# A change to a kernel

A Trainium2 kernel in raw Bass. Each change is traced through the code before it is run; then its result is given, and at the end why.

## The inputs

From the reference program:

~~~python
D_MODEL = 1024
BATCH = 1
SEQ = 512
DEPTH = 2
GRID_W = 64
CTX_LEN = 256
D_MIX = D_MODEL
BRANCH_W = D_MIX // 2
A_HEADS = 8
A_QK = BRANCH_W // (2 * A_HEADS)
A_V = 2 * A_QK
CONV_W = 3
C_HEADS = 8
C_HEAD_DIM = BRANCH_W // C_HEADS
NA_KH = 8
NA_KW = 16
D_GROUPS = 8
D_GROUP_W = BRANCH_W // D_GROUPS
Q_BLOCK = 128
ROPE_BASE = 10000.0
EPS = 1e-6
N_EVEN = (DEPTH + 1) // 2
N_ODD = DEPTH // 2
EVEN_IN = 8 * BRANCH_W
ODD_IN = 6 * BRANCH_W
DEPTH_2 = 1
SSD_HEADS = 8
SSD_HEAD_DIM = 64
SSD_D = SSD_HEADS * SSD_HEAD_DIM
SSD_GROUPS = 2
SSD_STATE = 128
SSD_CONV = 4
SSD_CHUNK = 128
SSD_CONV_DIM = SSD_D + 2 * SSD_GROUPS * SSD_STATE
SSD_COLS = SSD_D + SSD_CONV_DIM + SSD_HEADS
RWKV_HEADS = 8
RWKV_HEAD_DIM = 64
RWKV_D = RWKV_HEADS * RWKV_HEAD_DIM
DECAY_LORA = 64
AAA_LORA = 64
GATE_LORA = 128
RWKV_COLS = 3 * RWKV_D + DECAY_LORA + AAA_LORA + GATE_LORA
RWKV_GN_EPS = 64e-5
D_MIX_2 = SSD_D + RWKV_D
D_IN = SSD_COLS + RWKV_COLS
D_FF = 2816
FFN_CONV = 3
NORM_EPS = 1e-6
def setup_inputs(seed=0):
    out = dict(first_inputs(seed))
    for name, value in second_inputs(seed + 1).items():
        if name != "x":
            out[name + "_2"] = value
    return out
def setup_inputs(seed=0):
    import zlib
    import numpy as np
    out = dict(_drawn_inputs(seed))
    spreads = {}
    factors = {'lam_a': 8.0,
     'rpb_c': 6.343,
     'ssd_conv_b_2': 3.525,
     'ssd_d_2': 3.027,
     'rwkv_w2_2': 8.0,
     'rwkv_a0_2': 4.118,
     'rwkv_k_k_2': 3.667,
     'rwkv_k_a_2': 2.803,
     'rwkv_ln_w_2': 3.634,
     'rwkv_ln_b_2': 8.0,
     'ffn_conv_b_2': 3.793}
    for name, (base, spread) in spreads.items():
        noise = np.random.default_rng([zlib.crc32(name.encode()), seed]).standard_normal(out[name].shape)
        drawn = base * np.exp(spread * noise) if base else spread * noise
        out[name] = __import__('jax').numpy.asarray(drawn.astype(out[name].dtype))
    for name, factor in factors.items():
        out[name] = (out[name] * factor).astype(out[name].dtype)
    return out
~~~

## The kernel

This version passes the check below. Parts that the changes do not touch are left out, as marked.

~~~python
from contextlib import ExitStack
import concourse.bass as bass
import numpy as np
from concourse import mybir
F32 = mybir.dt.float32
F32R = mybir.dt.float32r
ALU = mybir.AluOpType
ACT = mybir.ActivationFunctionType
AX = mybir.AxisListType
P = 128
D = 1024
KD = D // P
S = 512
L = 256
TX = S // P
TC = L // P
NT = TX + TC
ST = S + L
# ... lines 19 to 26 left out
C_HEADS = 8
C_HD = 64
GRID_W = 64
ROWS = S // GRID_W
NA_KW = 16
BIAS_SLOTS = 2 * ROWS - 2
# ... lines 33 to 40 left out
    def __init__(self, eng, sem, base=0):
        self.eng, self.sem, self.base, self.n = eng, sem, base, 0
# ... lines 43 to 49 left out
class Env:
# ... lines 51 to 54 left out
    def semaphore(self, name):
# ... lines 56 to 64 left out
def bank(env, b, width=BANK, at=0):
    return env.PS[:, b * BANK + at : b * BANK + at + width]
CW = 256
PASSES = ((0, 0), (0, 1), (1, 0))
class Ring:
    def __init__(self, env, name, source, chunks, ahead=False):
        self.env, self.nc, self.source, self.chunks = env, env.nc, source, chunks
        self.hi_done, self.lo_done = env.semaphore(name + "_hi_done"), env.semaphore(name + "_lo_done")
# ... lines 73 to 93 left out
    def prefetch_next(self, sp, source, counted=False):
# ... lines 95 to 99 left out
    def hi(self, act, i, s, freed=None):
# ... lines 101 to 103 left out
        self.nc.scalar.copy(self.env.parts[s][:, 0], self.env.raw[s][:]).then_inc(self.hi_done, 1)
    def lo(self, pool, c, s):
        pool.wait_ge(self.hi_done, c + 1)
        env = self.env
        self.nc.gpsimd.tensor_tensor(env.parts[s][:, 1], env.raw[s][:], env.parts[s][:, 0].bitcast(F32), ALU.subtract).then_inc(
            self.lo_done, 1)
# ... lines 110 to 116 left out
        env = self.env
# ... lines 118 to 126 left out
        env = self.env
# ... lines 128 to 136 left out
def stage_norm(env, name, streams, xs, tmp, ring, loads=()):
    nc = env.nc
    tiles = sum(s[1] for s in streams)
    with ExitStack() as ctx:
        sem = lambda n: env.semaphore(f"{name}_{n}")
        ss = ctx.enter_context(nc.sbuf_tensor(f"{name}_ss", [P, tiles], F32))
        squares, mean_ready, root_ready, scaled, dve_step = sem("squares"), sem("mean"), sem("root"), sem("scaled"), sem("step")
        turned, read, hi_done = sem("turned"), sem("read"), sem("hi_done")
        lo_even, lo_odd = sem("lo_even"), sem("lo_odd")
        each = [(x, t, t0 + t) for x, n, t0, _g, _s in streams for t in range(n)]
        half = each[: tiles // 2], each[tiles // 2 :]
        jobs = [(s, k) for k in range(KD) for s in streams]
# ... lines 149 to 152 left out
        with nc.Block() as block:
# ... lines 154 to 158 left out
            def _(act):
# ... lines 160 to 165 left out
                for j, ((x, n, t0, _g, _s), k) in enumerate(jobs):
                    act.wait_ge(read, j + 1)
                    nc.scalar.copy(env.tok[:, 0, k, t0 * P : (t0 + n) * P], tmp[:, j % 4, 0 : n * P]).then_inc(hi_done, 1)
            @block.gpsimd
            def _(pool):
                for s in range(2):
                    ring.lo(pool, s, s)
                for j in range(0, len(jobs), 2):
                    pool.wait_ge(hi_done, j + 1)
                    nc.gpsimd.tensor_tensor(*lo_operands(j), ALU.subtract).then_inc(lo_even, 1)
            @block.vector
            def _(dve):
# ... lines 178 to 183 left out
                nc.vector.tensor_scalar(ss[:], ss[:], 1.0 / D, EPS, ALU.mult, ALU.add).then_inc(mean_ready, 1)
# ... lines 185 to 189 left out
                def lo(j):
                    dve.wait_ge(hi_done, j + 1)
                    nc.vector.tensor_tensor(*lo_operands(j), ALU.subtract).then_inc(lo_odd, 1)
                for j, ((x, n, t0, gain, shift), k) in enumerate(jobs):
                    dve.wait_ge(turned, j + 1)
                    if j >= 4:
                        dve.wait_ge(lo_odd if j % 2 else lo_even, (j - 4) // 2 + 1)
# ... lines 197 to 214 left out
def stage_out(env, name, streams, mix, source, Y, following):
    nc = env.nc
    jobs = [(x, t, t0 + t, gate) for x, n, t0, gate in streams for t in range(n)]
# ... lines 218 to 221 left out
    with ExitStack() as ctx:
        sem = lambda n: env.semaphore(f"{name}_{n}")
        sb = lambda n, shape: ctx.enter_context(nc.sbuf_tensor(f"{name}_{n}", shape, F32))
        ss, total, junk = sb("ss", [P, tiles, NC]), sb("total", [P, tiles, 1]), sb("junk", [P, CW])
        hi_done, lo_done, product, read, squared = sem("mix_hi"), sem("mix_lo"), sem("product"), sem("read"), sem("squared")
        mean_ready, root_ready, step, gated = sem("mean"), sem("root"), sem("step"), sem("gated")
        ring = Ring(env, name, source, NC)
        with nc.Block() as block:
# ... lines 230 to 241 left out
            def _(act):
                ring.hi(act, 0, 0)
                for k in range(KD):
                    nc.scalar.copy(env.tok[:, 0, k, :], mix[k]).then_inc(hi_done, 1)
                    if k == 3:
                        ring.hi(act, 0, 1)
                for n, (c, t) in enumerate(units):
# ... lines 249 to 257 left out
            def _(pe):
# ... lines 259 to 265 left out
                for n, (c, t) in enumerate(units):
# ... lines 267 to 274 left out
            def _(dve):
                st = Steps(dve, step)
                for k in range(KD):
                    dve.wait_ge(hi_done, k + 1)
                    nc.vector.tensor_tensor(env.tok[:, 1, k, :], mix[k], env.tok[:, 0, k, :].bitcast(F32), ALU.subtract).then_inc(lo_done, 1)
                for n, (c, t) in enumerate(units):
# ... lines 281 to 283 left out
                st.link(nc.vector.tensor_reduce(total[:], ss[:], AX.X, ALU.add))
                nc.vector.tensor_scalar(total[:, :, 0], total[:, :, 0], 1.0 / D, EPS, ALU.mult, ALU.add).then_inc(mean_ready, 1)
# ... lines 286 to 288 left out
                for x, t, at, _g in jobs:
# ... lines 290 to 292 left out
MOD_FIRST, MOD_LATE, MW = 8, 16, CW // 4
def mod_product(env, b, cond, slot):
    for k in range(KD):
        for j in range(4):
            m = env.nc.tensor.matmul(
                env.PS[32 * j : 32 * (j + 1), b * BANK : b * BANK + MW], cond[:, k, :], slot[:, k, j * MW : (j + 1) * MW],
                start=k == 0, stop=k == KD - 1)
    return m
def mod_columns(env, b, mod_row, chunks):
    halves = env.ident[:].rearrange("p (k x) -> p k x", x=2 * 32)
    for i, n in enumerate(chunks):
        for h in range(2):
            out = env.PS[h * MW : (h + 1) * MW, b * BANK + 4 * i : b * BANK + 4 * (i + 1)].rearrange("p (k r) -> p k r", r=2)
            m = env.nc.tensor.matmul(out, mod_row[:, n * MW : (n + 1) * MW], halves[:, :, 32 * h : 32 * h + 2], start=True, stop=True)
    return m
def mod_rows(env, b, mod_row, first, r):
    for i in range(2):
        out = bank(env, b + i).rearrange("p (c j x) -> p c j x", c=2, j=4)
        rows = mod_row[:, (first + 2 * i) * MW : (first + 2 * i + 2) * MW].rearrange("p (c x) -> p c x", x=MW)
# ... lines 312 to 315 left out
def stage_even_front(env, name, ring, pT, vN, tok_at):
    nc, A = env.nc, env.A
    COPIED, MULTIPLIED = EVEN_CHUNKS
    SLOTS = 4
    TILES = 2 * (COPIED + MULTIPLIED)
    with ExitStack() as ctx:
        sem = lambda n: env.semaphore("front_" + n)
        sb = lambda n, shape: ctx.enter_context(nc.sbuf_tensor("front_" + n, shape, F32))
        cond, npre = sb("cond", [P, KD, 32]), sb("npre", [P, 2, KD, 2])
        lam, lam_t, lam_s, ss = sb("lam", [P, 4, A_QK]), sb("lam_t", [P, A_QK]), sb("lam_s", [P, 2]), sb("ss", [P, NT])
        slots = [nc.alloc_sbuf_tensor_at(f"front_w{s}", [P, KD, CW], F32, offset=tok_at + s * KD * CW * 4) for s in range(SLOTS)]
# ... lines 327 to 347 stand in the diff
        jobs = [(s, k) for k in range(KD) for s in streams]
        x_bank, c_bank = lambda n: bank(env, n % 3), lambda n: bank(env, 3 + n % 2, L)
# ... lines 350 to 361 stand in the diff
                for n in range(SLOTS, MOD_FIRST):
# ... lines 363 to 368 stand in the diff
                    for p in (2 * c - 4, 2 * c - 3):
                        if p < MOD_LATE:
                            if p:
                                sp.wait_ge(late_ready, p)
                            sp.dma_start(late, A["w_mod"][MOD_FIRST + p]).then_inc(late_in, 16)
            @block.gpsimd
# ... lines 375 to 383 stand in the diff
            @block.tensor
            def _(pe):
                def turn(j):
                    (x, n, t0, _r), k = jobs[j]
                    if j >= 4:
                        pe.wait_ge(raw_odd if j % 2 else raw_even, (j - 4) // 2 + 1)
                    for t in range(n):
                        if k == 0:
                            pe.wait_ge(scaled, order.index(t0 + t) + 1)
                        m = nc.tensor.transpose(bank(env, 4 + j % 4, P, t * P), xs[:, t0 + t, k * P : (k + 1) * P], env.ident[:])
                    m.then_inc(turned, 1)
                pe.wait_ge(cond_ready, 1)
# ... lines 396 to 407 stand in the diff
                    if f == 0:
                        pe.wait_ge(ring.lo_done, n // 2 + 1)
                    if n >= 3:
                        pe.wait_ge(x_out, n - 2)
                    if n >= 2:
                        pe.wait_ge(c_out, n - 1)
                    out, tokens = (x_bank(n), c_bank(n)), ((0, S), (S, ST))
                    if n == 0:
                        pe.wait_ge(affine, 2)
# ... lines 417 to 424 stand in the diff
                                        o, env.parts[0][:, wp, k, 0:P], env.tok[:, tp, k, a:b], start=k == 0 and i == 0, stop=k == KD - 1 and i == 2)
                        m.then_inc(tile_ready, 1)
                    else:
                        ring.transposed(s, f, out, tokens).then_inc(tile_ready, 1)
                    if n < MOD_LATE:
# ... lines 430 to 432 left out
                        mod_product(env, 5 + n % 2, cond, late).then_inc(late_ready, 1)
                    if n == MOD_LATE:
                        pe.wait_ge(late_added, MOD_LATE)
                        mod_columns(env, 7, mod_row, range(12, 20)).then_inc(late_cols, 1)
                    if n in (MOD_LATE, MOD_LATE + 2, MOD_LATE + 4):
# ... lines 438 to 440 left out
                        mod_rows(env, 5, mod_row, (8, 8, 20)[g], (0, 1, 0)[g]).then_inc(rows_ready, 1)
                for n, (s, t) in enumerate(vjobs):
# ... lines 443 to 445 left out
                        pe.wait_ge(x_out, TILES + n - 2)
                    else:
                        pe.wait_ge(v_out, n - 2)
# ... lines 449 to 464 stand in the diff
                nc.scalar.activation(lam_s[:], lam_s[:], ACT.Exp).then_inc(lam_exp, 1)
                act.wait_ge(x_in, 16)
                act.wait_ge(c_in, 16)
                for x, t, at in (each[i] for i in order[::2]):
                    nc.scalar.activation(xs[:, at, :], x[:, t, :], ACT.Square, accum_out=ss[:, at : at + 1]).then_inc(squares, 1)
                act.wait_ge(mean_ready, 1)
                nc.scalar.activation(ss[:], ss[:], ACT.Sqrt).then_inc(root_ready, 1)
                ring.hi(act, 0, 0)
# ... lines 473 to 481 stand in the diff
                    nc.scalar.copy(pT[:, n, S:ST], c_bank(n)).then_inc(c_out, 1)
                    if n % 2:
                        c = n // 2 + 2
# ... lines 485 to 493 left out
            def _(dve):
                st = Steps(dve, step)
                def added(n, b):
                    return nc.vector.tensor_tensor(
                        mod_row[:, n * MW : (n + 1) * MW], bank(env, b, MW), bmod[:, n * MW : (n + 1) * MW], ALU.add)
                def affines(l, b, done):
# ... lines 500 to 505 stand in the diff
                        lam_t[:], lam[:, 2 * j, :], lam[:, 2 * j + 1, :], 1.0, 0.0, ALU.mult, ALU.add, lam_s[:, j : j + 1]
                    ).then_inc(lam_dot, 1)
                    dve.wait_ge(lam_dot, j + 1)
                dve.wait_ge(lam_exp, 1)
# ... lines 510 to 517 stand in the diff
                    st.inc(nc.vector.tensor_tensor_reduce(
                        xs[:, at, :], x[:, t, :], x[:, t, :], 1.0, 0.0, ALU.mult, ALU.add, ss[:, at : at + 1]))
                dve.wait_ge(step, st.n)
                dve.wait_ge(squares, NT // 2)
                nc.vector.tensor_scalar(ss[:], ss[:], 1.0 / D, EPS, ALU.mult, ALU.add).then_inc(mean_ready, 1)
                dve.wait_ge(root_ready, 1)
# ... lines 524 to 534 stand in the diff
                affines(0, 0, affine)
# ... lines 536 to 549 stand in the diff
                        nc.vector.tensor_copy(pT[:, n, 0:S], x_bank(n)).then_inc(x_out, 1)
                    else:
                        tile = E_Z * FT + n - 2 * COPIED
                        if n == 2 * COPIED:
                            dve.wait_ge(gate_done, 1)
                        nc.vector.tensor_tensor(pT[:, tile, 0:S], x_bank(n), pT[:, tile, 0:S], ALU.mult).then_inc(x_out, 1)
                        nc.vector.tensor_tensor(pT[:, tile, S:ST], c_bank(n), pT[:, tile, S:ST], ALU.mult).then_inc(c_out, 1)
                    if n < MOD_LATE:
                        dve.wait_ge(late_ready, n + 1)
                        added(MOD_FIRST + n, 5 + n % 2).then_inc(late_added, 1)
                    if n == MOD_LATE:
                        dve.wait_ge(late_cols, 1)
# ... lines 562 to 567 stand in the diff
                    if n == 0:
                        dve.wait_ge(rows_read, 3)
                    dve.wait_ge(v_ready, n + 1)
                    nc.vector.tensor_copy(vN[:, t, s * CW : (s + 1) * CW], bank(env, (TILES + n) % 3, CW)).then_inc(v_out, 1)
def stage_rope(env, pT, qk, taps):
    nc, A = env.nc, env.A
    with ExitStack() as ctx:
        sem = lambda name: env.semaphore("rc_" + name)
        sb = lambda name, shape: ctx.enter_context(nc.sbuf_tensor("rc_" + name, shape, F32))
# ... lines 577 to 580 left out
        roped, hi_done, lo_done = sem("roped"), sem("hi_done"), sem("lo_done")
        with nc.Block() as block:
# ... lines 583 to 588 left out
            def _(act):
                for n in range(2 * FT):
                    act.wait_ge(roped, n + 1)
                    nc.scalar.copy(qk[:, 0, n, :], pT[:, n, :]).then_inc(hi_done, 1)
# ... lines 593 to 600 left out
            def _(pool):
                for n in range(2 * FT):
                    pool.wait_ge(hi_done, n + 1)
                    nc.gpsimd.tensor_tensor(qk[:, 1, n, :], pT[:, n, :], qk[:, 0, n, :].bitcast(F32), ALU.subtract).then_inc(lo_done, 1)
            @block.vector
            def _(dve):
                st = Steps(dve, dve_step)
                dve.wait_ge(tables_in, 48)
                st.link(nc.vector.tensor_scalar(pT[:, 0:FT, S:ST], pT[:, 0:FT, S:ST], A_QK**-0.5, None, ALU.mult))
# ... lines 610 to 619 left out
def stage_diff_attention(env, pT, qk, vN, taps, O):
# ... lines 621 to 623 left out
    UNITS = GROUP * NT
    with ExitStack() as ctx:
        sem = lambda name: env.semaphore("da_" + name)
        sb = lambda name, shape: ctx.enter_context(nc.sbuf_tensor("da_" + name, shape, F32))
        stack = [ctx.enter_context(nc.sbuf_tensor(f"da_stack{h}", [P, 2, 2, ST], F32R)) for h in range(2)]
# ... lines 629 to 638 left out
        def unit(u):
            hh, qt = u // NT, u % NT
            return hh, qt, (ST if qt < TX else L), (list(range(NT)) if qt < TX else list(range(TX, NT)))
        with nc.Block() as block:
            @block.gpsimd
            def _(pool):
# ... lines 645 to 652 left out
                with pool.Fori(0, GROUPS) as i:
                    for r in range(GROUP):
                        pool.wait_ge(scores_ready[1], UNITS * i + NT * (r + 1))
                        load(r, i)
            @block.tensor
            def _(pe):
                for m in range(2):
                    pe.sem_inc(scores_ready[m], 2 * NT)
# ... lines 661 to 702 left out
            def _(act):
                for f in range(FT):
                    nc.scalar.activation(y[:, f, :], pT[:, E_Z * FT + f, :], ACT.Copy, scale=taps[:, f, 1:2]).then_inc(based, 1)
# ... lines 706 to 709 left out
                with act.Fori(0, GROUPS) as i:
                    n0 = UNITS * i
                    def exps(u):
                        _, _, n, _ = unit(u)
                        act.wait_ge(combined, n0 + u + 1)
                        for m in range(2):
                            act.wait_ge(max_ready[m], n0 + u + 1)
                            nc.scalar.activation(
                                ex[u % 2][m][:, 0:n], env.PS[:, 2 * m * BANK : 2 * m * BANK + n], ACT.Exp,
                                bias=neg_max[:, m : m + 1], accum_out=sums[:, u % 2, m : m + 1]).then_inc(exp_done[m], 1)
                    def copy_out(u):
# ... lines 721 to 723 left out
                        nc.scalar.copy(atT[u % 2][:, 0:n], env.PS[:, T0 : T0 + n]).then_inc(turned_out, 1)
                    def out(u):
                        hh, qt, _, _ = unit(u)
                        act.wait_ge(pv_ready, n0 + u + 3)
                        nc.scalar.activation(
                            O[:, qt, bass.ds((i * GROUP + hh) * A_V, A_V)],
                            env.PS[:, O0 + (u % 2) * BANK : O0 + (u % 2) * BANK + A_V],
                            ACT.Copy, scale=recip[:, u % 8, 0:1]).then_inc(o_out, 1)
# ... lines 732 to 739 left out
            def _(dve):
# ... lines 741 to 756 left out
                with dve.Fori(0, GROUPS) as i:
                    n0 = UNITS * i
                    st = Steps(dve, dve_step, conv_steps + 2 * UNITS * i)
                    def maximum(u, m):
                        _, _, n, _ = unit(u)
                        dve.wait_ge(scores_ready[m], n0 + u + 1 + 2 * NT)
# ... lines 763 to 791 left out
def stage_diff_post(env, pT, O):
    nc = env.nc
    G = NT * A_HEADS
    with ExitStack() as ctx:
        sem = lambda name: env.semaphore("dp_" + name)
        sb = lambda name, shape: ctx.enter_context(nc.sbuf_tensor("dp_" + name, shape, F32))
# ... lines 798 to 800 left out
        step, mean_ready, root_ready, normed, turned, mixed = (
            sem("step"), sem("mean"), sem("root"), sem("normed"), sem("turned"), sem("mixed"))
        with nc.Block() as block:
# ... lines 804 to 807 left out
            def _(dve):
# ... lines 809 to 815 left out
                nc.vector.tensor_tensor(heads, heads, ss[:].unsqueeze(2).to_broadcast([P, G, A_V]), ALU.mult).then_inc(normed, 1)
# ... lines 817 to 827 left out
            def _(pe):
                pe.wait_ge(normed, 1)
# ... lines 830 to 834 left out
def layer_even(env, gain, shift):
    nc, A = env.nc, env.A
    with ExitStack() as layer:
        sb = lambda scope, name, shape: scope.enter_context(nc.sbuf_tensor("even_" + name, shape, F32))
        pT, vN = sb(layer, "pT", [P, 5 * FT, ST]), sb(layer, "v", [P, NT, BW])
        flat = pT[:].rearrange("p n t -> p (n t)")
# ... lines 841 to 859 left out
def stage_odd_proj(env, ring, pT, kT, vN, uN):
    nc = env.nc
    ONLY_X, KEYS = ODD_CHUNKS
    with ExitStack() as ctx:
        sem = lambda name: env.semaphore("odd_" + name)
        tile_ready, x_out, c_out, n_ready, n_out = sem("tile_ready"), sem("x_out"), sem("c_out"), sem("natural_ready"), sem("natural_out")
        x_bank, c_bank = lambda j: bank(env, j % 4), lambda j: bank(env, 4 + j, L)
        jobs = [(ONLY_X + KEYS + s, vN, t) for s in range(2) for t in range(NT)]
        jobs += [(ONLY_X + KEYS + 2 + s, uN, t) for s in range(2) for t in range(TX)]
        with nc.Block() as block:
# ... lines 870 to 903 left out
            def _(act):
# ... lines 905 to 907 left out
                for j in range(2 * KEYS):
                    act.wait_ge(tile_ready, 2 * ONLY_X + j + 1)
                    nc.scalar.copy(kT[:, j, S:ST], c_bank(j)).then_inc(c_out, 1)
# ... lines 911 to 925 left out
def stage_fourier(env, pT, kT, uN, q_parts, k_parts):
    nc, A = env.nc, env.A
    with ExitStack() as ctx:
        sem = lambda name: env.semaphore("ff_" + name)
        sb = lambda name, shape: ctx.enter_context(nc.sbuf_tensor("ff_" + name, shape, F32))
# ... lines 931 to 934 left out
        hi_done, lo_done = sem("hi_done"), sem("lo_done")
        splits = [(q_parts, pT[:, f, :], f) for f in range(FT)] + [(k_parts, kT[:, f, :], f) for f in range(FT)]
        with nc.Block() as block:
# ... lines 938 to 942 left out
            def _(act):
                act.wait_ge(scaled, 1)
                for parts, x, f in splits:
                    nc.scalar.copy(parts[:, 0, f, :], x).then_inc(hi_done, 1)
                for j in range(1, 2 * FT, 2):
                    act.wait_ge(token_ready, j + 1)
                    nc.scalar.copy(mid[:, j // 2, j % 2, :], bank(env, j % 4)).then_inc(token_out, 1)
# ... lines 950 to 954 left out
            def _(pool):
                for n, (parts, x, f) in enumerate(splits):
                    pool.wait_ge(hi_done, n + 1)
                    nc.gpsimd.tensor_tensor(parts[:, 1, f, :], x, parts[:, 0, f, :].bitcast(F32), ALU.subtract).then_inc(lo_done, 1)
# ... lines 959 to 984 left out
def stage_neighbourhood(env, kT, vN, q_parts, k_parts, O):
    nc, A = env.nc, env.A
# ... lines 987 to 990 left out
    with ExitStack() as ctx:
        sem = lambda name: env.semaphore("na_" + name)
        sb = lambda name, shape: ctx.enter_context(nc.sbuf_tensor("na_" + name, shape, F32))
        bias = sb("bias", [P, C_HEADS, BIAS_SLOTS * GRID_W])
# ... lines 995 to 999 left out
        bias_in, more_bias_in = sem("bias_in"), sem("more_bias_in")
# ... lines 1001 to 1004 left out
        with nc.Block() as block:
            @block.sync
            def _(sp):
                for pairs, arrived in ((slice(0, GROUP), bias_in), (slice(GROUP, C_HEADS), more_bias_in)):
                    sp.dma_start(bias[:, pairs], A["na_bias"][:, pairs]).then_inc(arrived, 16)
# ... lines 1010 to 1064 left out
            def _(act):
                act.sem_inc(exp_done, 2)
                act.sem_inc(turned_out, 1)
                with act.Fori(0, GROUPS) as i:
# ... lines 1069 to 1076 left out
                    def copy_out(u):
                        act.wait_ge(turned, n0 + u + 3)
                        act.wait_ge(pv_ready, n0 + u + 1)
                        nc.scalar.copy(exT[u % 2][:], env.PS[:, T0 : T0 + ST]).then_inc(turned_out, 1)
# ... lines 1081 to 1086 left out
            def _(dve):
                dve.sem_inc(o_out, 2)
                dve.wait_ge(bias_in, 16)
                with dve.Fori(0, GROUPS) as i:
# ... lines 1091 to 1102 left out
                    def maximum(u, written):
                        dve.wait_ge(dve_step, st.base + written)
                        nc.vector.tensor_reduce(neg_max[:, u % 2 : u % 2 + 1], top[:, u % 2, :], AX.X, ALU.max, negate=True).then_inc(max_ready, 1)
# ... lines 1106 to 1137 left out
        sem = lambda name: env.semaphore("np_" + name)
# ... lines 1139 to 1151 left out
def layer_odd(env, gain, shift):
    nc, A = env.nc, env.A
    with ExitStack() as layer:
        sb = lambda name, shape: layer.enter_context(nc.sbuf_tensor("odd_" + name, shape, F32))
# ... lines 1156 to 1173 left out
T_XS, T_B, T_C, T_R, T_K, T_V, T_LO, T_GL = 0, 4, 6, 8, 12, 16, 20, 21
# ... lines 1175 to 1177 left out
    nc, A = env.nc, env.A
# ... lines 1179 to 1181 left out
        sem = lambda name: env.semaphore("sec_" + name)
# ... lines 1183 to 1262 left out
def stage_ssd_prep(env, pT, dtN, V):
    nc, C2 = env.nc, env.C2
    with ExitStack() as ctx:
        sem = lambda name: env.semaphore("ssp_" + name)
        sb = lambda name, shape: ctx.enter_context(nc.sbuf_tensor("ssp_" + name, shape, F32))
# ... lines 1268 to 1345 left out
def stage_ssd(env, V, zN, mix):
    nc, C2 = env.nc, env.C2
    with ExitStack() as ctx:
        sem = lambda name: env.semaphore("ssd_" + name)
        sb = lambda name, shape: ctx.enter_context(nc.sbuf_tensor("ssd_" + name, shape, F32))
# ... lines 1351 to 1355 left out
        diag_ready, scores_ready, new_ready, y_read, state_ready, step, mean_ready, turned, normed = (
            sem("diag"), sem("scores"), sem("new"), sem("y_read"), sem("state"), sem("step"), sem("mean"), sem("turned"),
            sem("normed"))
        squared, junk = sem("squared"), sq[:, BW : 2 * BW].rearrange("p (g c) -> p g c", g=2)
        units = [(t, g) for t in range(TX) for g in range(2)]
        with nc.Block() as block:
# ... lines 1362 to 1432 left out
            def _(dve):
# ... lines 1434 to 1473 left out
                flat = y[:].rearrange("p t c -> p (t c)")
# ... lines 1475 to 1488 left out
        sem = lambda name: env.semaphore("rws_" + name)
# ... lines 1490 to 1529 left out
def stage_rwkv_features(env, pT, W, G, quarter):
    nc, C2 = env.nc, env.C2
    with ExitStack() as ctx:
        sem = lambda name: env.semaphore("rwf_" + name)
# ... lines 1534 to 1549 left out
        with nc.Block() as block:
            @block.scalar
            def _(act):
                lo, gl = pT[:, T_LO, :], pT[:, T_GL, :]
# ... lines 1554 to 1672 left out
def stage_rwkv_core(env, pT, W, G, y):
    nc, C2 = env.nc, env.C2
    PAIRS = 2 * TX
    with ExitStack() as ctx:
        sem = lambda name: env.semaphore("rwc_" + name)
# ... lines 1678 to 1684 left out
        flat = lambda s: pT[:, s : s + 2, :].rearrange("p n t -> p (n t)")
# ... lines 1686 to 1700 left out
        with nc.Block() as block:
# ... lines 1702 to 1831 left out
            def _(act):
                for lv in range(1, LEVELS):
                    for b in range(2):
# ... lines 1835 to 1837 left out
                        nc.scalar.copy(pairs(t1(b)), by_head(4 * b)).then_inc(t1_out[b], 1)
                def solved(t):
                    act.wait_ge(w_ready, t + 1)
                    for m in range(2):
                        nc.scalar.copy(w_parts[m][:, t, :].rearrange("p (f h l) -> p f h l", h=2, l=HD), by_pair(0, m)).then_inc(w_out, 1)
                def valued(t):
                    act.wait_ge(n_ready, t + 1)
                    nc.scalar.copy(tokens(0, t), by_chunk(6, 0)).then_inc(n_out, 1)
                    out = y[:, :, t * P : (t + 1) * P].rearrange("p f (c l) -> p f c l", l=HD)
                    nc.scalar.copy(out, by_chunk(6, 1)).then_inc(n_out, 1)
# ... lines 1848 to 1906 left out
def stage_rwkv_post(env, pT, W, G, y):
    nc, C2 = env.nc, env.C2
    old = env.retired()
    with ExitStack() as ctx:
        sem = lambda name: env.semaphore("rwp_" + name)
        var = ctx.enter_context(nc.sbuf_tensor("rwp_var", [P, P], F32))
        mean_ready, centred, squared, sums_ready, var_ready, root_ready, inverse_ready, spread_ready, normed, shifted = (
            sem("mean"), sem("centred"), sem("squared"), sem("sums"), sem("var"), sem("root"), sem("inverse"), sem("spread"), sem("normed"), sem("shifted"))
        sq = G[:, G_RB]
        with nc.Block() as block:
# ... lines 1917 to 1932 left out
            def _(dve):
                for f in range(FT):
                    dve.wait_ge(mean_ready, f + 1)
                    nc.vector.tensor_tensor(y[:, f, :], y[:, f, :], bank(env, f), ALU.subtract).then_inc(centred, 1)
# ... lines 1937 to 1942 left out
                for f in range(FT):
                    nc.vector.scalar_tensor_tensor(
                        by_tile(y[:, f, :]), by_tile(y[:, f, :]), C2["ln_w"][:, f : f + 1], spread_view(env, 4, f), ALU.mult, ALU.mult).then_inc(normed, 1)
                for f in range(FT):
                    dve.wait_ge(normed, f + 1)
# ... lines 1948 to 1964 left out
def stage_ffn_up(env, ring, down_ring, fT, yb, taps, conv_b):
    nc, A = env.nc, env.A
    with ExitStack() as ctx:
        sem = lambda name: env.semaphore("ffu_" + name)
        ready, based, conv_done, gated, product_done, hi_done, lo_done, step = (
# ... lines 1970 to 1973 left out
        with nc.Block() as block:
# ... lines 1975 to 1994 left out
            def _(act):
                def pair(n, s, i, more):
# ... lines 1997 to 2002 left out
                    for half in range(2):
                        tap = taps[:, half, col(n), 2:3].rearrange("p a b -> p (a b)")
                        nc.scalar.activation(
                            yb[:, s, half, :], bank(env, 2 * s + half), ACT.Identity, bias=conv_b[:, half, col(n)], scale=tap).then_inc(based, 1)
# ... lines 2007 to 2009 left out
                    nc.scalar.copy(f_part(0, n), yb[:, s, 0, :]).then_inc(hi_done, 1)
# ... lines 2011 to 2016 left out
            def _(dve):
                dve.sem_inc(conv_done, 2)
                dve.sem_inc(lo_done, 2)
                with dve.Fori(0, LOOPS) as i:
                    st = Steps(dve, step, 4 * i)
                    for s in range(2):
# ... lines 2023 to 2037 left out
                        dve.wait_ge(hi_done, n + 1)
                        nc.vector.tensor_tensor(f_part(1, n), yb[:, s, 0, :], f_part(0, n).bitcast(F32), ALU.subtract).then_inc(lo_done, 1)
def stage_ffn_down(env, ring, fT, gate, Y):
    nc, A = env.nc, env.A
    with ExitStack() as ctx:
        sem = lambda name: env.semaphore("ffd_" + name)
# ... lines 2044 to 2049 left out
        with nc.Block() as block:
# ... lines 2051 to 2085 left out
            def _(dve):
                st = Steps(dve, step)
                for t in range(TX):
                    s = ss[:, t : t + 1]
                    dve.wait_ge(squared, t + 1)
                    nc.vector.tensor_scalar(s, s, 1.0 / D, EPS, ALU.mult, ALU.add).then_inc(mean_ready, 1)
# ... lines 2092 to 2094 left out
                    nc.vector.tensor_tensor(env.X[:, t, :], env.X[:, t, :], Y[:, t % 2, :], ALU.add).then_inc(updated, 1)
# ... lines 2096 to 2103 left out
def layer_second(env):
    nc, A = env.nc, env.A
    pre = lambda k: env.pre2[:, k : k + 1]
    with ExitStack() as block2:
        sb2 = lambda name, shape: block2.enter_context(nc.sbuf_tensor("b2_" + name, shape, F32))
        gates, env.pre2, pre_ffn = sb2("gates", [P, 2, D]), sb2("pre_mix", [P, KD]), sb2("pre_ffn", [P, KD])
        taps, conv_b = sb2("ffn_taps", [P, 2, FF_T, 3]), sb2("ffn_conv_b", [P, 2, FF_T])
        with ExitStack() as mixers:
            sb = lambda name, shape: mixers.enter_context(nc.sbuf_tensor("mix_" + name, shape, F32))
            env.C2 = {n: sb(n, s) for n, s in SHAPES2.items()}
            env.consts_in = env.semaphore("b2_consts_in")
            small_in = block2.enter_context(nc.semaphore("b2_small_in"))
            with nc.Block() as block:
                @block.scalar
                def _(act):
                    act.dma_start(env.pre2[:], A["pre_mix"]).then_inc(small_in, 16)
                    act.wait_ge(small_in, 16)
            pT, mix = sb("pT", [P, 22, S]), sb("mix", [P, KD, S])
            flat = pT[:].rearrange("p n t -> p (n t)")
# ... lines 2123 to 2165 left out
def build_program(nc, A, out):
    env = Env()
    env.nc, env.A = nc, A
    env.stage_semaphores = []
    with ExitStack() as ctx:
        sb = lambda name, shape: ctx.enter_context(nc.sbuf_tensor(name, shape, F32))
        env.PS = ctx.enter_context(nc.psum_tensor("banks", [P, 8 * BANK], F32))
        env.X = sb("resid_x", [P, TX, D])
        env.ident = sb("identity", [P, P])
        env.gain = sb("gain", [P, 2, KD, 2])
        env.shift = sb("shift", [P, 2, KD, 2])
        env.neg_lam = sb("neg_lam", [P, 1])
        env.subln = sb("subln_col", [P, 1])
        env.raw = [sb(f"weight_chunk{s}", [P, KD, CW]) for s in range(2)]
        env.raw_in = [ctx.enter_context(nc.semaphore(f"weight_chunk_in{s}")) for s in range(2)]
        env.raw_count = [0, 0]
        env.even_stacked = [ctx.enter_context(nc.semaphore(f"even_stacked{s}")) for s in range(2)]
        env.odd_stacked = [ctx.enter_context(nc.semaphore(f"odd_stacked{s}")) for s in range(2)]
        gain = lambda l, r: lambda k: env.gain[:, l, k, r : r + 1]
        shift = lambda l, r: lambda k: env.shift[:, l, k, r : r + 1]
        with ExitStack() as first:
            env.CX = first.enter_context(nc.sbuf_tensor("resid_ctx", [P, TC, D], F32))
            env.gate = first.enter_context(nc.sbuf_tensor("gate", [P, 3, D], F32))
# ... lines 2189 to 2192 left out
        with nc.Block() as block:
            @block.sync
            def _(sp):
                sp.dma_start(out.rearrange("b (t p) d -> p (b t) d", p=P), env.X[:]).then_inc(stored, 16)
# ... lines 2197 to 2200 left out
def columns(v, tile=P):
    return np.ascontiguousarray(v.reshape(-1, tile).T)
# ... lines 2203 to 2216 left out
def dft_constants():
# ... lines 2218 to 2221 left out
    scale = 1.0 / np.sqrt(S * C_HD)
    token = np.stack([np.cos(at), np.sin(at)]).reshape(2, TX, P, S).transpose(2, 0, 1, 3)
    pair = np.eye(P // C_HD)
    feature = np.stack([np.kron(pair, np.cos(af)), -np.kron(pair, np.sin(af))]) * scale
    return np.ascontiguousarray(token, np.float32), np.ascontiguousarray(feature.transpose(1, 0, 2), np.float32)
def window_bias(rpb):
# ... lines 2228 to 2234 left out
    return np.ascontiguousarray(both.reshape(P, C_HEADS, BIAS_SLOTS * GRID_W))
def second_constants():
# ... lines 2237 to 2247 left out
    return {k: np.ascontiguousarray(v, np.float32) for k, v in c.items()}
def second_arrays(I):
# ... lines 2250 to 2257 left out
    a["c2_ssd_taps"] = I["ssd_conv_w_2"][0].reshape(4, 8, P).transpose(2, 1, 0)
# ... lines 2259 to 2264 left out
    a["c2_r_k"] = np.where(same[:, None], I["rwkv_r_k_2"][0].reshape(FT, P).T[:, :, None], np.float32(0))
# ... lines 2266 to 2271 left out
    up = I["ffn_w_up_2"][0].reshape(D, 2, FF_T, P).transpose(0, 2, 1, 3).reshape(D, 2 * D_FF)
    a["ffn_up"] = chunked(up)
    a["ffn_taps"] = I["ffn_conv_w_2"][0].reshape(3, 2, FF_T, P).transpose(3, 1, 2, 0)
    a["ffn_conv_b"] = I["ffn_conv_b_2"][0].reshape(2, FF_T, P).transpose(2, 0, 1)
    a["ffn_down"] = I["ffn_w_down_2"][0].reshape(FF_T // 2, 2, P, D).transpose(0, 2, 1, 3)
    return a
def host_arrays(I):
    a = {}
    a["x"], a["ctx"] = I["x"][0], I["ctx"][0]
    cond = np.zeros((P, KD, 32), np.float32)
    cond[:, :, 0:2] = np.stack([I["c"][0], I["c_ctx"]], -1).reshape(KD, P, 2).transpose(1, 0, 2)
    a["cond"] = cond
# ... lines 2284 to 2290 stand in the diff
    a["ident"] = np.eye(P, dtype=np.float32)
    a["subln"] = np.ascontiguousarray(np.tile(I["subln_a"][0], 2)[:, None])
    halves = lambda branches: [2 * b + h for b in branches for h in range(BW // CW)]
    w = I["w_in_even"][0].copy()
    maps = w[:, 0 : 2 * BW].reshape(D, 2, A_HEADS * A_QK // P, P // A_QK, 2, A_QK)
    w[:, 0 : 2 * BW] = maps.transpose(0, 1, 4, 2, 3, 5).reshape(D, 2 * BW)
    a["w_in_even"] = chunked(w)[halves([0, 1, 3, 6, 7, 5, 4, 2])]
    a["rope"], a["rope_swap"] = rope_constants()
    a["conv_b"] = np.ascontiguousarray(I["conv_b"][0].reshape(3, FT, P).transpose(2, 1, 0))
# ... lines 2300 to 2305 left out
def kernel(**inputs):
# ... lines 2307 to 2309 left out
    arrays = {"in_" + k: np.ascontiguousarray(v) for k, v in host_arrays(inputs).items()}
    nc = bacc.Bacc("TRN2", target_bir_lowering=False, num_devices=1)
    A = {k[3:]: nc.dram_tensor(k, v.shape, mybir.dt.from_np(v.dtype), kind="ExternalInput").ap() for k, v in arrays.items()}
    out = nc.dram_tensor("out", (1, S, D), F32, kind="ExternalOutput").ap()
# ... lines 2314 to 2316 left out
~~~

## The check

Each version is built for the chip and then run in the instruction-level simulator with its race detector on. The run must end, and the outputs must be finite and agree with the reference within bounds. A version can fail by a data race, a semaphore race, a deadlock, NaN or inf, wrong values, a read of memory that it has not written, or a refusal by the build. The simulator fills memory that was never written with NaN and refuses most reads of bytes that still belong to an earlier tile.

## Change 1, to the kernel above

~~~diff
--- before.py
+++ after.py
@@ -327,21 +327,23 @@
         flat = pT[:].rearrange("p n t -> p (n t)")
         xs = flat[:, 0 : NT * D].rearrange("p (t d) -> p t d", d=D)
         turned_x = flat[:, NT * D : 2 * NT * D].rearrange("p (k t) -> p k t", t=ST)
+        xs_turned = flat[:, 0 : NT * D].rearrange("p (k t) -> p k t", t=ST)
         late = flat[:, 2 * NT * D : 2 * NT * D + KD * CW].rearrange("p (k n) -> p k n", n=CW)
         v_flat = vN[:].rearrange("p t c -> p (t c)")
         mod_row, bmod = v_flat[:, 0 : 24 * MW], v_flat[:, 24 * MW : 48 * MW]
+        gates_in, bias_in, cleared = sem("gates_in"), sem("bias_in"), sem("cleared")
         cond_in, cond_ready, small_in, x_in, c_in = sem("cond_in"), sem("cond_ready"), sem("small_in"), sem("x_in"), sem("c_in")
         w_in = [sem(f"w_mod_in{s}") for s in range(SLOTS)]
         mod_ready, mod_added, cols_ready, affine = sem("mod_ready"), sem("mod_added"), sem("cols_ready"), sem("affine")
         lam_dot, lam_exp, step = sem("lam_dot"), sem("lam_exp"), sem("step")
         squares, mean_ready, root_ready, scaled, turned, raw_even, raw_odd = (
             sem("squares"), sem("mean"), sem("root"), sem("scaled"), sem("turned"), sem("raw_even"), sem("raw_odd"))
-        normed, hi_done, lo_even, lo_odd = sem("normed"), sem("hi_done"), sem("lo_even"), sem("lo_odd")
+        normed, hi_done, lo_pool, lo_dve = sem("normed"), sem("hi_done"), sem("lo_pool"), sem("lo_dve")
         late_in, late_ready, late_added, late_cols, late_affine, rows_ready, rows_read = (
             sem("late_in"), sem("late_ready"), sem("late_added"), sem("late_cols"), sem("late_affine"), sem("rows_ready"), sem("rows_read"))
         tile_ready, x_out, c_out, gate_done, v_ready, v_out = (
             sem("tile_ready"), sem("x_out"), sem("c_out"), sem("gate_done"), sem("v_ready"), sem("v_out"))
-        SMALL = 16 * 8
+        SMALL = 16 * 4
         streams = [(env.X, TX, 0, 0), (env.CX, TC, TX, 1)]
         each = [(x, t, t0 + t) for x, n, t0, _r in streams for t in range(n)]
         order = (0, 4, 1, 5, 2, 3)
@@ -350,12 +352,17 @@
         vjobs = [(s, t) for s in range(2) for t in range(NT)]
         job_cols = lambda j: slice(jobs[j][0][2] * P, (jobs[j][0][2] + jobs[j][0][1]) * P)
         job_raw = lambda j: turned_x[:, jobs[j][1], job_cols(j)]
+        job_norm = lambda j: xs_turned[:, jobs[j][1], job_cols(j)]
+        on_pool = lambda j: (j // 2 + j % 2) % 2 == 0
         job_part = lambda j, part: env.tok[:, part, jobs[j][1], job_cols(j)]
         with nc.Block() as block:
             @block.sync
             def _(sp):
                 def weights(c):
                     sp.dma_start(env.raw[c % 2][:], A["w_in_even"][c]).then_inc(env.raw_in[c % 2], 16)
+                sp.dma_start(cond[:], A["cond"]).then_inc(cond_in, 16)
+                sp.dma_start(env.X[:], A["x"].rearrange("(t p) d -> p t d", p=P)).then_inc(x_in, 16)
+                sp.dma_start(env.CX[:], A["ctx"].rearrange("(t p) d -> p t d", p=P)).then_inc(c_in, 16)
                 for s in range(SLOTS):
                     sp.dma_start(slots[s][:], A["w_mod"][s]).then_inc(w_in[s], 16)
                 weights(0)
@@ -363,6 +370,8 @@
                     sp.wait_ge(mod_ready, n - SLOTS + 1)
                     sp.dma_start(slots[n % SLOTS][:], A["w_mod"][n]).then_inc(w_in[n % SLOTS], 16)
                 weights(1)
+                for n, l in enumerate((0, 0, 1)):
+                    sp.dma_start(env.gate[:, n, :], A["norm_post"][l].partition_broadcast(P)).then_inc(gates_in, 16)
                 for c in range(2, ring.chunks):
                     sp.wait_ge(ring.lo_done, c - 1)
                     weights(c)
@@ -375,9 +384,10 @@
             def _(pool):
                 def lo(j):
                     pool.wait_ge(hi_done, j + 1)
-                    nc.gpsimd.tensor_tensor(job_part(j, 1), job_raw(j), job_part(j, 0).bitcast(F32), ALU.subtract).then_inc(lo_even, 1)
+                    pool.wait_ge(normed, j + 1)
+                    nc.gpsimd.tensor_tensor(job_part(j, 1), job_norm(j), job_part(j, 0).bitcast(F32), ALU.subtract).then_inc(lo_pool, 1)
                 ring.lo(pool, 0, 0)
-                for j in range(0, len(jobs), 2):
+                for j in filter(on_pool, range(len(jobs))):
                     lo(j)
                 for c in range(1, ring.chunks):
                     ring.lo(pool, c, c % 2)
@@ -396,12 +406,12 @@
                 for n in range(MOD_FIRST):
                     pe.wait_ge(w_in[n % SLOTS], 16 * (n // SLOTS + 1))
                     if n >= SLOTS:
-                        pe.wait_ge(mod_added, n - SLOTS + 2)
+                        pe.wait_ge(mod_added, n - SLOTS + 1)
                     mod_product(env, n % SLOTS, cond, slots[n % SLOTS]).then_inc(mod_ready, 1)
-                    if n >= SLOTS:
-                        for j in range(4 * (n - SLOTS), 4 * (n - SLOTS) + 4):
+                    if n < SLOTS:
+                        for j in range(4 * n, 4 * n + 4):
                             turn(j)
-                pe.wait_ge(mod_added, MOD_FIRST + 1)
+                pe.wait_ge(mod_added, MOD_FIRST)
                 mod_columns(env, 0, mod_row, range(MOD_FIRST)).then_inc(cols_ready, 1)
                 for n in range(TILES):
                     s, f = n // 2 % 2, n % 2
@@ -417,8 +427,8 @@
                         pe.wait_ge(raw_odd, KD)
                         pe.wait_ge(raw_even, KD)
                         for k in range(KD):
-                            pe.wait_ge(lo_even, k + 1)
-                            pe.wait_ge(lo_odd, k + 1)
+                            pe.wait_ge(lo_pool, k + 1)
+                            pe.wait_ge(lo_dve, k + 1)
                             for i, (wp, tp) in enumerate(PASSES):
                                 for o, (a, b) in zip(out, tokens):
                                     m = nc.tensor.matmul(
@@ -449,16 +459,13 @@
                     ring.natural(s, t, bank(env, (TILES + n) % 3, CW)).then_inc(v_ready, 1)
             @block.scalar
             def _(act):
-                act.dma_start(cond[:], A["cond"]).then_inc(cond_in, 16)
-                act.dma_start(env.X[:], A["x"].rearrange("(t p) d -> p t d", p=P)).then_inc(x_in, 16)
-                act.dma_start(env.CX[:], A["ctx"].rearrange("(t p) d -> p t d", p=P)).then_inc(c_in, 16)
                 act.dma_start(env.ident[:], A["ident"]).then_inc(small_in, 16)
-                act.dma_start(bmod, A["b_mod"]).then_inc(small_in, 16)
                 act.dma_start(npre[:], A["norm_pre"]).then_inc(small_in, 16)
                 act.dma_start(lam[:], A["lam_a"].partition_broadcast(P)).then_inc(small_in, 16)
                 act.dma_start(env.subln[:], A["subln"]).then_inc(small_in, 16)
-                for n, l in enumerate((0, 0, 1)):
-                    act.dma_start(env.gate[:, n, :], A["norm_post"][l].partition_broadcast(P)).then_inc(small_in, 16)
+                act.wait_ge(cleared, 1)
+                for j in range(4):
+                    act.dma_start(bmod[32 * j : 32 * j + 2], A["b_mod"][j]).then_inc(bias_in, 16)
                 act.wait_ge(cond_in, 16)
                 nc.scalar.activation(cond[:], cond[:], ACT.Silu).then_inc(cond_ready, 1)
                 act.wait_ge(lam_dot, 2)
@@ -473,9 +480,12 @@
                 for j in range(0, len(jobs), 2):
                     act.wait_ge(turned, j + 1)
                     nc.scalar.copy(job_raw(j), bank(env, 4 + j % 4, jobs[j][0][1] * P)).then_inc(raw_even, 1)
+                act.wait_ge(affine, 2)
                 for j in range(len(jobs)):
-                    act.wait_ge(normed, j + 1)
-                    nc.scalar.copy(job_part(j, 0), job_raw(j)).then_inc(hi_done, 1)
+                    act.wait_ge(raw_odd, j // 2 + 1)
+                    (_x, _n, _t, r), k = jobs[j]
+                    nc.scalar.activation(
+                        job_part(j, 0), job_raw(j), ACT.Identity, bias=env.shift[:, 0, k, r : r + 1], scale=env.gain[:, 0, k, r : r + 1]).then_inc(hi_done, 1)
                 ring.hi(act, 0, 1)
                 for n in range(2 * COPIED):
                     act.wait_ge(tile_ready, n + 1)
@@ -500,6 +510,8 @@
                     cols = bank(env, b, 4 * MOD_FIRST).rearrange("p (j k r) -> p j k r", j=2, k=KD)
                     nc.vector.scalar_tensor_tensor(env.gain[:, l], cols[:, 1], 1.0, npre[:, l], ALU.add, ALU.mult).then_inc(done, 1)
                     nc.vector.tensor_copy(env.shift[:, l], cols[:, 0]).then_inc(done, 1)
+                nc.vector.memset(v_flat, 0.0).then_inc(cleared, 1)
+                dve.wait_ge(cleared, 1)
                 dve.wait_ge(small_in, SMALL)
                 for j in range(2):
                     nc.vector.tensor_tensor_reduce(
@@ -510,8 +522,6 @@
                 st.link(nc.vector.tensor_tensor(env.neg_lam[:], lam_s[:, 1:2], lam_s[:, 0:1], ALU.subtract))
                 st.link(nc.vector.tensor_scalar(env.neg_lam[:], env.neg_lam[:], -LAM_INIT0, None, ALU.add))
                 st.link(nc.vector.tensor_scalar(env.subln[:], env.subln[:], 1.0 - LAM_INIT0, None, ALU.mult))
-                nc.vector.memset(mod_row, 0.0).then_inc(mod_added, 1)
-                dve.wait_ge(mod_added, 1)
                 dve.wait_ge(x_in, 16)
                 dve.wait_ge(c_in, 16)
                 for x, t, at in (each[i] for i in order[1::2]):
@@ -524,11 +534,12 @@
                 st.link(nc.vector.reciprocal(ss[:], ss[:]))
                 for x, t, at in (each[i] for i in order):
                     nc.vector.tensor_scalar(xs[:, at, :], x[:, t, :], ss[:, at : at + 1], None, ALU.mult).then_inc(scaled, 1)
+                dve.wait_ge(bias_in, 16 * 4)
                 for n in range(MOD_FIRST):
                     dve.wait_ge(mod_ready, n + 1)
                     added(n, n % SLOTS).then_inc(mod_added, 1)
-                    if n >= SLOTS:
-                        for j in (4 * (n - SLOTS) + 1, 4 * (n - SLOTS) + 3):
+                    if n < SLOTS:
+                        for j in (4 * n + 1, 4 * n + 3):
                             dve.wait_ge(turned, j + 1)
                             nc.vector.tensor_copy(job_raw(j), bank(env, 4 + j % 4, jobs[j][0][1] * P)).then_inc(raw_odd, 1)
                 dve.wait_ge(cols_ready, 1)
@@ -536,14 +547,17 @@
                 dve.wait_ge(affine, 2)
                 def lo(j):
                     dve.wait_ge(hi_done, j + 1)
-                    nc.vector.tensor_tensor(job_part(j, 1), job_raw(j), job_part(j, 0).bitcast(F32), ALU.subtract).then_inc(lo_odd, 1)
+                    dve.wait_ge(normed, j + 1)
+                    nc.vector.tensor_tensor(job_part(j, 1), job_norm(j), job_part(j, 0).bitcast(F32), ALU.subtract).then_inc(lo_dve, 1)
                 for j, ((_x, n, t0, r), k) in enumerate(jobs):
                     dve.wait_ge(raw_odd if j % 2 else raw_even, j // 2 + 1)
                     nc.vector.tensor_scalar(
-                        job_raw(j), job_raw(j), env.gain[:, 0, k, r : r + 1], env.shift[:, 0, k, r : r + 1], ALU.mult, ALU.add).then_inc(normed, 1)
-                    if j % 2 and j >= 2:
+                        job_norm(j), job_raw(j), env.gain[:, 0, k, r : r + 1], env.shift[:, 0, k, r : r + 1], ALU.mult, ALU.add).then_inc(normed, 1)
+                    if j >= 2 and not on_pool(j - 2):
                         lo(j - 2)
-                lo(len(jobs) - 1)
+                for j in (len(jobs) - 2, len(jobs) - 1):
+                    if not on_pool(j):
+                        lo(j)
                 for n in range(TILES):
                     dve.wait_ge(tile_ready, n + 1)
                     if n < 2 * COPIED:
@@ -562,6 +576,7 @@
                         affines(1, 7, late_affine)
                     if n in (MOD_LATE, MOD_LATE + 2, MOD_LATE + 4):
                         g = (n - MOD_LATE) // 2
+                        dve.wait_ge(gates_in, 16 * 3)
                         dve.wait_ge(rows_ready, g + 1)
                         nc.vector.tensor_tensor(env.gate[:, g, :], env.PS[:, 5 * BANK : 7 * BANK], env.gate[:, g, :], ALU.mult).then_inc(rows_read, 1)
                 for n, (s, t) in enumerate(vjobs):
@@ -2284,7 +2299,7 @@
     a["w_mod"] = np.concatenate([chunked(I["w_mod"][l]) for l in range(2)])
     b_mod = np.zeros((4, 32, 24, MW), np.float32)
     b_mod[:, 0:2] = I["b_mod"].reshape(24, 4, MW).transpose(1, 0, 2)[:, None]
-    a["b_mod"] = b_mod.reshape(P, 24 * MW)
+    a["b_mod"] = np.ascontiguousarray(b_mod[:, 0:2].reshape(4, 2, 24 * MW))
     a["norm_pre"] = np.ascontiguousarray(np.broadcast_to(I["norm_pre"].reshape(2, KD, P).transpose(2, 0, 1)[..., None], (P, 2, KD, 2)))
     a["norm_post"] = I["norm_post"]
     a["lam_a"] = I["lam_a"][0]
~~~

### Trace

1. Hunks in order.
- Names: `xs_turned` is a view of `flat[:, 0:NT*D]`. `gates_in`, `bias_in` and `cleared` are new, and `lo_even`/`lo_odd` become `lo_pool`/`lo_dve`. `SMALL` goes from 128 to 64.
- Helpers: `job_norm` is added on `xs_turned`, and `on_pool` divides the lo jobs.
- SP: loads of `cond`, `env.X` and `env.CX` move here, and three `env.gate` loads are added on `gates_in`.
- Pool: lo reads `job_norm(j)` and waits on `hi_done` and `normed`, over the `on_pool` jobs.
- PE: `mod_added` thresholds drop by one, the turns move to n = 0..3, and the lo waits are renamed.
- ACT: loads are removed, `bmod` is loaded as four two-row pieces after `cleared`, and hi becomes an Identity activation with gain and shift.
- DVE: memset of all `v_flat`, wait on `bias_in`, raw copies at n < 4, `job_norm` output, new lo order, wait on `gates_in`.
- Host: `b_mod` becomes [4, 2, 1536].

2. Sizes. `flat` has 20*768 = 15360 words. `xs` and `xs_turned` take 0..6143, `turned_x` takes 6144..12287, and `late` takes 12288..14335. `v_flat` has 6*512 = 3072 words: `mod_row` 0..1535 and `bmod` 1536..3071. All views fit. `bmod[32*j : 32*j+2]` is [2, 1536], equal to `A["b_mod"][j]`.

3. Are the unloaded rows of `bmod` defined, and is the memset ordered with the loads? `nc.vector.memset(v_flat, 0.0).then_inc(cleared, 1)` covers them, and ACT waits `cleared` before its four DMAs. DVE waits `bias_in` 64, the full total of four increments of 16, before `added`. The Trainium skill says only the full increment shows landed data; the total meets that. `mod_row` is rewritten by DVE after its own `wait_ge(cleared, 1)`. Closed.

4. Small loads. Identity, `npre`, `lam` and `subln` give 4*16 = 64 = `SMALL`. PE reads `env.ident` after `scaled`, which DVE raises after `small_in`. The gate loads total 48, and `dve.wait_ge(gates_in, 16 * 3)` precedes the first product. Closed.

5. Can PE, ACT and DVE block each other? PE n = 0 makes product 0, then turns 0..3 after `scaled`. DVE after scaling waits `mod_ready` 1, adds, then copies jobs 1 and 3 on `turned` 2 and 4. ACT copies jobs 0 and 2. At n = 1, turn(4) needs `raw_even` 1 and turn(5) needs `raw_odd` 1, both reachable. At n = 3, turn(15) needs `raw_odd` 6, which is job 11. At n = 4, `mod_added` 1 is already due, and the slot refill needs `mod_ready` 1. At n = 7, `mod_added` 4 frees bank 3. `mod_columns` then waits 8, the exact total without the old memset increment. ACT's early wait on `cleared` needs only DVE's first instruction. No cycle appears.

6. Banks. Products use 0..3 and turns use 4..7. Tile 0 uses banks 0 and 3 after `affine` 2 and `mod_added` 8. The late product in bank 5 comes after `pe.wait_ge(raw_odd, KD)` and `raw_even` KD. Closed.

7. Does `job_norm(0)`, words 0..511, overwrite `xs` before PE has turned it? All 16 turns precede `mod_columns` on PE, and DVE waits `cols_ready`. The skill states that matmuls complete in program order. Closed.

8. Lo division. `on_pool` is true for j = 0, 3, 4, 7, 8, 11, 12, 15, and DVE has 1, 2, 5, 6, 9, 10, 13, 14. Each k has one of each, in rising k, so `lo_pool` and `lo_dve` at k+1 cover jobs 2k and 2k+1. DVE runs lo(1) at j = 3, lo(2) at j = 4, lo(13) at j = 15, and lo(14) in the tail. Both readers wait `normed` j+1, DVE's own write included. The first `pT` output overwrites `xs_turned` only after PE has seen 8 and 8. Closed.

9. Values. ACT rounds scale*x+bias once, while DVE rounds its multiply and add in its own way. Lo is `job_norm` minus the stored hi, so hi plus lo still represents the DVE result. The pointer operands come from `env.gain` and `env.shift`, ordered by `act.wait_ge(affine, 2)`. The `tok` bytes shared with the slots are written only after all products. Closed.

10. Who orders ACT's read of `job_raw(j)`? For odd j the writer is DVE, and `act.wait_ge(raw_odd, j // 2 + 1)` names that copy. For even j the writer is ACT itself, by `nc.scalar.copy(job_raw(j), ...).then_inc(raw_even, 1)`, and no ACT wait on `raw_even` is printed. Does another chain cover it? `affine` 2 follows `cols_ready`, which follows turn(14), which waited `raw_even` (14-4)//2+1 = 6. Six increments are jobs 0, 2, 4, 6, 8, 10. So those six reads are ordered.

11. Jobs 12 and 14 are increments 7 and 8. At j = 12, ACT waits `raw_odd` 7, which is DVE's copy of job 13. That copy waited `turned` 14, and turn(13) waited only `raw_odd` 5. At j = 14, `raw_odd` 8 comes from job 15, whose turn waited `raw_odd` 6. DVE waits `raw_even` 7 and 8 only in its norm loop, after `affine`, and ACT no longer waits `normed`. PE waits `raw_even` KD only at tile 0. No semaphore path joins ACT's copies of jobs 12 and 14 to ACT's reads of them.

12. Does ACT's queue order stand in for it? Its queue is FIFO, but the skill shows a stale ScalarE accumulator output when the next op reads it with no semaphore; its DVE account says one intervening op removes the stale read. Here twelve or more activations intervene, so silicon would probably give right values. A detector going by semaphores would still see a write and a read unordered. The surrounding code guards such pairs at a distance: DVE waits `raw_odd` for its own copies, and in `stage_rwkv_post` it waits `normed, f + 1` after a loop of four writes. The old hi copy was covered through `normed`, since DVE had waited `raw_even`. The Trainium skill does not say how the simulator judges this.

13. Weighing. Addresses, counts, banks and progress close. The one open place is ACT's read of `job_raw(12)`, then `job_raw(14)`, with an uncovered write by the same engine. If the detector accepts queue order on one engine, the version should pass. The waits the code keeps for same-engine dependences point the other way, so the forecast is a data race on `turned_x`, with a real chance of a pass.

Verdict before the run: it fails with a data race (chance of passing: 38 in 100).

### Result

The version failed with a data race.

~~~text
RaceCondition: Single-core race (core 0)
READ(even_pT) without proper synchronization with prior op WRITE(even_pT) which is Activation instruction #22, but this READ is only synchronized with Activation instructions through #21.
Prior Instruction I-2899 : ACT TensorCopy wait:S[front_turned]>=13 out=[dt.float32@even_pT_set+10752:[[15360, 128], [1, 512]]] in=[dt.float32@banks_set+2048:[[4096, 128], [1, 512]]]  update:S[front_raw_even]++1
Current Instruction I-2928 : ACT Activation wait:S[front_raw_odd]>=7 out=[dt.float32r@even_token_parts_set+4608:[[12288, 128], [1, 512]]] in=[dt.float32@even_pT_set+10752:[[15360, 128], [1, 512]], dt.float32@shift_set+12:[[32, 128], [1, 1]], dt.float32@gain_set+12:[[32, 128], [1, 1]], 0] func=ActivationFunctionType.Identity  update:S[front_hi_done]++1
~~~

## Trying a fix

Step 11 found it. `even_pT_set+10752` is 6144 + 6*768, `job_raw(12)`; I-2899, after `turned` 13, is its ACT copy, instruction #22. I-2928 reads it behind `raw_odd` 7 only, so it needs `raw_even` 7, and job 14 needs 8.

~~~diff
--- before.py
+++ after.py
@@ -483,5 +483,5 @@
                 act.wait_ge(affine, 2)
                 for j in range(len(jobs)):
-                    act.wait_ge(raw_odd, j // 2 + 1)
+                    act.wait_ge(raw_odd if j % 2 else raw_even, j // 2 + 1)
                     (_x, _n, _t, r), k = jobs[j]
                     nc.scalar.activation(
~~~

Each read now waits for the copy that wrote its job: `raw_even` 7 and 8 cover jobs 12 and 14, and `raw_odd` still covers odd jobs. Both semaphores reach 8 without this loop, so no deadlock is added. The dropped `raw_odd` waits for even jobs guarded nothing they read. A second fault behind the first, in the new lo order or in the values, remains the main risk and is small. Chance of passing: 88 in 100.

The patched version passed the check.

The patched version passed in the simulator and was not run on a chip. The pass confirms that the added `raw_even` waits close the reported pair, and job 14 with it. The patch cures the fault, adds no order beyond what each read needs, and gives up neither an overlap nor a part of the change. The printed code shows no other place to mend, though no run tested the change's other hunks alone.

## Why change 1 failed

The deciding rule comes from the message: ACT's queue order does not order its own write before its later read, so the read needs a wait, or a chain of waits, that covers the write, or an explicit drain. In the earlier kernel `act.wait_ge(normed, j + 1)` gave that chain, because DVE had waited for the raw copy before its norm.

The failing version was not run on a chip, so harm there is not shown. The Trainium skill reports stale ScalarE data when the next op reads an accumulator output with no semaphore; here one copy and 12 activations intervene.

The trace in hindsight. Step 11 decided it, on the count begun in step 10; both hold.

The doubt in step 12, whether the detector accepts queue order on one engine, is settled for ACT: it does not, even with 13 ACT instructions between write and read (copy 14 and the hi jobs 0 to 11). The patched version passed with every other hunk in place, so nothing else in the change fails this check. In step 9, the sharing of `tok` bytes with the slots rested on an allocation of `tok` that is left out. The run stopped before it could report job 14; the patched version's wait covers it too.

To carry over. When a consumer moves from a wait on another engine's result to a direct wait, list the producer of every index it reads, its own engine included. Then count how far each remaining chain reaches for the last indices, since a chain may cover the first six increments and miss the last two.
